# A change to a kernel

A Trainium2 kernel in raw Bass for eight cores. Each change is traced through the code before it is run; then its result is given, and at the end why.

## The inputs

From the reference program:

~~~python
D_MODEL = 1024
BATCH = 8
SEQ = 4096
DEPTH = 2
D_FF = 2816
HEAD_DIM = 64
W_A = 256
A_BLOCKS = 4
A_BLOCK_W = W_A // A_BLOCKS
LRU_C = 8.0
LRU_CONV = 4
N_Q_HEADS = 8
N_KV_HEADS = 2
W_B = N_Q_HEADS * HEAD_DIM
WINDOW = 128
BLK = 128
W_C = 256
C_GROUPS = 4
C_CONV = 31
D_MIX = W_A + W_B + W_C
OFF_LRU_X = 0
OFF_LRU_GATE = OFF_LRU_X + W_A
OFF_Q = OFF_LRU_GATE + W_A
OFF_K = OFF_Q + W_B
OFF_V = OFF_K + N_KV_HEADS * HEAD_DIM
OFF_GLU = OFF_V + N_KV_HEADS * HEAD_DIM
D_IN_PROJ = OFF_GLU + 2 * W_C
NORM_EPS = 1e-6
LN_EPS = 1e-5
NEG_BIG = -1e30
kernel_name = "hymba_style_lru_swa_conformer_macaron"
def setup_inputs(seed: int = 0) -> dict:
    key = jax.random.key(seed)
    ks = iter(jax.random.split(key, 40))
    L = DEPTH
    def nrm(shape, scale):
        return scale * jax.random.normal(next(ks), shape, jnp.float32)
    def gain(shape):
        return 1.0 + 0.05 * jax.random.normal(next(ks), shape, jnp.float32)
    a0 = jax.random.uniform(next(ks), (L, W_A), jnp.float32, minval=0.9, maxval=0.999)
    return {
        "x": jax.random.normal(next(ks), (BATCH, SEQ, D_MODEL), jnp.float32),
        "ffn1_pre_g": gain((L, D_MODEL)),
        "ffn1_w_gu": nrm((L, D_MODEL, 2 * D_FF), D_MODEL ** -0.5),
        "ffn1_w_down": nrm((L, D_FF, D_MODEL), D_FF ** -0.5),
        "ffn1_post_g": gain((L, D_MODEL)),
        "mix_pre_g": gain((L, D_MODEL)),
        "w_in": nrm((L, D_MODEL, D_IN_PROJ), D_MODEL ** -0.5),
        "lru_conv_w": nrm((L, LRU_CONV, W_A), LRU_CONV ** -0.5),
        "lru_conv_b": nrm((L, W_A), 0.02),
        "lru_w_a": nrm((L, A_BLOCKS, A_BLOCK_W, A_BLOCK_W), A_BLOCK_W ** -0.5),
        "lru_b_a": nrm((L, W_A), 0.02),
        "lru_w_x": nrm((L, A_BLOCKS, A_BLOCK_W, A_BLOCK_W), A_BLOCK_W ** -0.5),
        "lru_b_x": nrm((L, W_A), 0.02),
        "lru_lambda": jnp.log(a0) - jnp.log1p(-a0),
        "attn_sinks": nrm((L, N_Q_HEADS), 0.5),
        "conv_w": nrm((L, C_CONV, W_C), C_CONV ** -0.5),
        "conv_b": nrm((L, W_C), 0.02),
        "conv_ln_g": gain((L, W_C)),
        "conv_ln_b": nrm((L, W_C), 0.02),
        "group_g": gain((L, D_MIX)),
        "w_out": nrm((L, D_MIX, D_MODEL), D_MIX ** -0.5),
        "mix_post_g": gain((L, D_MODEL)),
        "ffn2_pre_g": gain((L, D_MODEL)),
        "ffn2_w_gu": nrm((L, D_MODEL, 2 * D_FF), D_MODEL ** -0.5),
        "ffn2_w_down": nrm((L, D_FF, D_MODEL), D_FF ** -0.5),
        "ffn2_post_g": gain((L, D_MODEL)),
    }
~~~

## The kernel

This version passes the check below. Parts that the changes do not touch are left out, as marked.

~~~python
import math
from contextlib import ExitStack
import numpy as np
import concourse.bass as bass
import concourse.mybir as mybir
from concourse.bass_utils import run_bass_kernel_spmd
F32 = mybir.dt.float32
BF16 = mybir.dt.bfloat16
AF = mybir.ActivationFunctionType
ALU = mybir.AluOpType
D = 1024
SEQ = 4096
# ... lines 13 to 15 left out
TCH = 512
NT = TCH // 128
NCH = SEQ // TCH
SLAB = 4096
EPS = 1e-6
LN_EPS = 1e-5
ENGS = ("sp", "act", "dve", "pool", "pe")
class Inst:
    __slots__ = ("eng", "emit", "dma", "seq", "signal", "waits", "snap", "id",
                 "semi", "semv", "prewait")
    def __init__(self, eng, emit, dma):
        self.eng = eng
        self.emit = emit
        self.dma = dma
# ... lines 30 to 61 left out
    free.sort(key=lambda d: -abs(d[0]))
# ... lines 63 to 99 left out
        ok = False
# ... lines 101 to 107 left out
class Prog:
    NDSEM = 8
# ... lines 110 to 119 left out
    def add(self, eng, emit, reads, writes, dma=False):
# ... lines 121 to 142 left out
        for jid in sorted(deps):
            J, raw = deps[jid]
            if J.dma:
# ... lines 146 to 148 left out
                inst.waits.append(J)
# ... lines 150 to 153 left out
            else:
# ... lines 155 to 160 left out
                inst.waits.append(J)
# ... lines 162 to 165 left out
        if dma:
            h = self.dma_hist[eng]
            if len(h) >= self.NDSEM:
                prev = h[len(h) - self.NDSEM]
                prev.signal = True
                inst.prewait = prev
# ... lines 172 to 195 left out
    def emit_all(self, es):
        nc = self.nc
        sems = {}
        for e in ENGS:
# ... lines 200 to 207 left out
            for k in range(nep):
                sems[(e, k)] = es.enter_context(nc.semaphore(f"c_{e}_{k}"))
# ... lines 210 to 213 left out
            if h:
                for k in range(self.NDSEM):
                    sems[(e, "d", k)] = es.enter_context(nc.semaphore(f"d_{e}_{k}"))
        lists = self.lists
        def run(engname, eng):
            for inst in lists[engname]:
                if inst.prewait is not None:
# ... lines 221 to 225 left out
                if inst.dma:
                    bi.then_inc(sems[inst.semi], 16)
                elif inst.signal:
                    bi.then_inc(sems[inst.semi], 1)
        with nc.Block() as block:
# ... lines 231 to 234 left out
            def _(e):
                run("act", e)
            @block.vector
            def _(e):
                run("dve", e)
            @block.gpsimd
            def _(e):
                run("pool", e)
            @block.tensor
            def _(e):
                run("pe", e)
    def act(self, out, in_, func, bias=None, scale=None, accum=None):
        reads = [in_]
        kw = {}
        if bias is not None:
            kw["bias"] = bias
            if not isinstance(bias, (int, float)):
                reads.append(bias)
        if scale is not None:
            kw["scale"] = scale
            if not isinstance(scale, (int, float)):
                reads.append(scale)
        writes = [out]
        if accum is not None:
            kw["accum_out"] = accum
            writes.append(accum)
        return self.add("act", lambda e: e.activation(out, in_, func, **kw), reads, writes)
    def tt(self, eng, out, a, b, op):
        return self.add(eng, lambda e: e.tensor_tensor(out, a, b, op), [a, b], [out])
    def ts(self, eng, out, a, s1, op0, s2=None, op1=None):
        reads = [a]
        if not isinstance(s1, (int, float)):
            reads.append(s1)
        if s2 is not None and not isinstance(s2, (int, float)):
            reads.append(s2)
        if op1 is None:
            return self.add(eng, lambda e: e.tensor_scalar(out, a, s1, None, op0), reads, [out])
        return self.add(eng, lambda e: e.tensor_scalar(out, a, s1, s2, op0, op1), reads, [out])
# ... lines 273 to 278 left out
    def copy(self, eng, out, in_):
        if eng == "act":
            return self.add("act", lambda e: e.activation(out, in_, AF.Copy), [in_], [out])
        return self.add(eng, lambda e: e.tensor_copy(out, in_), [in_], [out])
    def recip(self, out, in_):
        return self.add("dve", lambda e: e.reciprocal(out, in_), [in_], [out])
    def memset(self, eng, out, val):
        return self.add(eng, lambda e: e.memset(out, val), [], [out])
# ... lines 287 to 291 left out
    def dma(self, q, out, in_, **kw):
        return self.add(q, lambda e: e.dma_start(out, in_, **kw), [in_], [out], dma=True)
class Heap:
# ... lines 295 to 306 left out
    def pop(self):
        a = self.a
        top = a[0]
        x = a.pop()
        n = len(a)
        if n:
            i = 0
            while True:
                k = 2 * i + 1
                if k >= n:
                    break
                if k + 1 < n and a[k + 1] < a[k]:
                    k += 1
                if a[k] >= x:
                    break
                a[i] = a[k]
                i = k
            a[i] = x
        return top
# ... lines 326 to 332 left out
        self.turn = 0
# ... lines 334 to 342 left out
        self.turn = None
class V:
# ... lines 345 to 357 left out
    def then(self, g):
        f = self.f
        return V(self.h, g if f is None else (lambda b: g(f(b))))
    def __getitem__(self, k):
        return self.then(lambda b: b[k])
    def rearrange(self, *a, **k):
        return self.then(lambda b: b.rearrange(*a, **k))
    def bitcast(self, d):
        return self.then(lambda b: b.bitcast(d))
def spread(ap, dims):
    return bass.AP(ap.tensor, ap.offset, [list(ap.ap[0])] + dims)
def shape0(x):
    return x.first() if isinstance(x, V) else x
# ... lines 371 to 377 left out
def in_psum(x):
    return shape0(x).tensor.name.startswith("psb")
# ... lines 380 to 387 left out
class Plan:
# ... lines 389 to 391 left out
        self.wr = {}
# ... lines 393 to 396 left out
    def buf(self, pool):
        return V(Buf(pool))
    def put(self, eng, calls, rd, wr, dur, nbytes=0, also=()):
# ... lines 400 to 403 left out
        op.alts = None
        op.id = len(self.ops)
        op.eng = eng
        op.calls = calls
        op.dur = dur
# ... lines 409 to 412 left out
        op.key = self.boost
# ... lines 414 to 463 left out
    def flex(self, *ways):
        alts = []
        for way in ways:
            self.hold = []
            way()
            held, self.hold = self.hold, None
            eng = held[0][0]
            alts.append((eng, [c for h in held for c in h[1]], sum(h[4] for h in held)))
            if len(alts) == 1:
                rd, wr = held[0][2], held[0][3]
        op = self.put(alts[0][0] if len(alts) == 1 else "any", alts[0][1], rd, wr, alts[0][2])
        op.eng = alts[0][0]
        op.alts = {e: (c, d) for e, c, d in alts}
        return op
# ... lines 478 to 483 left out
    def run(self):
# ... lines 485 to 492 left out
        avail = {e: [] for e in ENGS}
        pend = {e: Heap() for e in ENGS}
        free_at = {e: 0.0 for e in ENGS}
# ... lines 496 to 504 left out
        now = 0.0
# ... lines 506 to 508 left out
        while done < len(ops):
            while giving.a and giving.a[0][0] <= now + 1e-9:
                _, _, pool, idx = giving.pop()
# ... lines 512 to 518 left out
            for e in ENGS:
                while free_at[e] <= now + 1e-9:
# ... lines 521 to 527 left out
                    for op in avail[e]:
# ... lines 529 to 531 left out
                        ok = True
                        for h in op.uses:
                            if h.idx is None and h not in op.takes:
                                ok = False
                        want = {}
                        for h in op.takes:
                            p = h.pool
                            if p.fifo and p.turn + want.get(p.name, 0) != h.turn:
                                ok = False
                                break
                            want[p.name] = want.get(p.name, 0) + 1
# ... lines 543 to 548 stand in the diff
                    if best is None:
                        break
                    op = best
                    avail[e].remove(op)
                    if op.alts:
                        for f in op.alts:
                            if f != e and op in avail[f]:
# ... lines 556 to 588 left out
            if done < len(ops):
# ... lines 590 to 593 left out
                if not events.a:
                    raise ValueError("the plan stops: " + str([(e, [o.id for o in avail[e]][:5]) for e in ENGS]))
                now = events.pop()
        self.order = order
        self.span = max(op.fin for op in ops)
        for op in order:
            for name, args, kw in op.calls:
                call = PROG_CALLS[name]
                call(self.P, *[place(x) for x in args], **{k: place(x) for k, x in kw.items()})
    def act(self, out, in_, func, bias=None, scale=None, accum=None):
        rd = [in_]
        wr = [out]
        kw = {}
        n = width(in_)
        dur = (n + (203 if in_psum(in_) else 238)) / 1200.0
        for k, x in (("bias", bias), ("scale", scale)):
            if x is None:
                continue
            kw[k] = x
            if not isinstance(x, (int, float)):
                rd.append(x)
                dur += 0.08
        if accum is not None:
            kw["accum"] = accum
            wr.append(accum)
            dur += 0.19
# ... lines 620 to 626 stand in the diff
        n = width(out)
# ... lines 628 to 641 stand in the diff
        if eng == "act":
            dur = (n + (203 if in_psum(in_) else 238)) / 1200.0
        elif eng == "dve":
            two = not in_psum(in_) or shape0(in_).dtype == BF16
            dur = (n / (2 if two else 1) + 151) / 960.0
        else:
            dur = (n * 1.6 + 100) / 1000.0
        return self.put(eng, [("copy", (eng, out, in_), {})], [in_], [out], dur)
    def recip(self, out, in_):
        return self.put("dve", [("recip", (out, in_), {})], [in_], [out], 0.18)
# ... lines 652 to 658 stand in the diff
        rd, wr, calls = [], list(ahead), []
        dur = 0.0
        for out, lhsT, rhs, start, stop in group:
            rd += [lhsT, rhs]
            wr.append(out)
            calls.append(("mm", (out, lhsT, rhs, start, stop), {}))
            c = max(width(rhs), 140) / 2400.0 + 0.0027
            dur += c * (4 if shape0(rhs).dtype == F32 else 1)
        return self.put("pe", calls, rd, wr, dur, also=also)
    def trs(self, group, ident):
        rd, wr, calls = [ident], [], []
# ... lines 670 to 674 left out
    def dma(self, out, in_, also=(), **kw):
        o = shape0(out)
        n = 1
        for d in o.ap:
            n *= d[1]
        n *= max(mybir.dt.size(o.dtype), mybir.dt.size(shape0(in_).dtype))
        return self.put("sp", [("dma", ("sp", out, in_), kw)], [in_], [out], DMA_ISSUE, nbytes=n, also=also)
# ... lines 682 to 708 left out
for _n, _w in [("g1", 8), ("gm", 8), ("g2", 8), ("gg", 8), ("lcw", 8), ("lcb", 2), ("ba", 2),
               ("bx", 2), ("lam", 2), ("c1", 2), ("c2", 2), ("hba", 2), ("hbx", 2), ("ccw", 62), ("ccb", 2),
               ("lng", 2), ("lnb", 2), ("snk", 8), ("esnk", 8)]:
    PC[_n] = (_o, _w)
    _o += _w
NPAR = _o
# ... lines 715 to 720 stand in the diff
    R = Plan(P)
    dr = {}
    x_d = nc.dram_tensor("x", [SEQ, D], F32, kind="ExternalInput").ap()
# ... lines 724 to 729 stand in the diff
            for s in range(ns):
                scr[(nm, l, s)] = nc.dram_tensor(f"scr_{nm}_{l}_{s}", [128, SLAB], BF16, kind="Internal").ap()
    with ExitStack() as es:
        def sb(name, shape, dt):
            return es.enter_context(nc.sbuf_tensor(name, shape, dt))
        def pool(name, n, shape, dt, fifo=False):
            return Pool(name, [sb(f"{name}{i}", shape, dt)[:] for i in range(n)], fifo)
        XR = [sb(f"xres{i}", [128, NT, D], F32) for i in range(2)]
        XNTS = [sb(f"xnT{i}", [128, 8, TCH], BF16) for i in range(2)]
# ... lines 739 to 765 stand in the diff
        MSK = sb("msk", [128, 2, 128], BF16)
        SM = sb("small", [128, 256], F32)
        BANKS = [es.enter_context(nc.psum_tensor(f"psb{i}", [128, 512], F32))[:] for i in range(8)]
# ... lines 769 to 784 stand in the diff
            if c + n > 256:
                c = 0
            smc[0] = c + n
            return SM[:, c:c + n]
        def par(l, name, i=0, n=1):
            o, w = PC[name]
            return PAR[:, l, o + i:o + i + n]
# ... lines 792 to 798 left out
        def load_cols(dst, vec, ncols):
            src = bass.AP(vec.tensor, vec.offset, [[1, 128], [128, ncols]])
            R.dma(dst, src, allow_slow_non_contiguous=True)
        def prep(l, first):
# ... lines 803 to 812 left out
            for nm, key, K in (("lcw", "lru_conv_w", 4), ("ccw", "conv_w", 31)):
                v = dr[key][l]
                for cc in range(2):
                    src = bass.AP(v.tensor, v.offset + cc * 128, [[1, 128], [256, K]])
# ... lines 817 to 819 left out
            t1 = small(2)
            R.act(t1, par(l, "lam", 0, 2), AF.Exp, scale=-1.0)
            t2 = small(2)
            R.act(t2, t1, AF.Ln, bias=1.0)
            R.ts("dve", par(l, "c1", 0, 2), t2, -8.0, ALU.mult)
            R.ts("dve", par(l, "c2", 0, 2), t2, -16.0, ALU.mult)
# ... lines 826 to 903 stand in the diff
            if nm in ("win", "wout"):
                h = R.buf(mring)
            elif (nm, l, s) not in made:
                return convert(nm, l, s).rearrange("p (a b) -> p a b", a=8)
            else:
# ... lines 909 to 923 stand in the diff
        def sigm(out, in_, scale=-1.0, bias=None):
# ... lines 925 to 932 stand in the diff
            rs = small()
            power(rs, ss, EPS)
            R.flex(lambda: R.act(xb, xt, AF.Copy, scale=rs), lambda: R.ts("dve", xb, xt, rs, ALU.mult),
                   lambda: R.ts("pool", xb, xt, rs, ALU.mult))
            p = R.buf(pt).bitcast(BF16)
            R.trs([(p[:, k * 128:(k + 1) * 128], xb[:, k * 128:(k + 1) * 128]) for k in range(8)], IDB[:])
            o = xnt[:, :, t * 128:(t + 1) * 128]
            i = p.rearrange("p (k c) -> p k c", k=8)
            R.flex(lambda: R.copy("act", o, i), lambda: R.copy("dve", o, i))
# ... lines 942 to 946 left out
        def evict(bank, gp, hh, sscale):
            tm = R.buf(tmpool)
            ss = small()
# ... lines 950 to 952 left out
        def residual(xr, t, parts, eps):
# ... lines 954 to 957 left out
            R.act(rs, rs, AF.Exp, scale=-0.5)
            for hh, tm in ((0, tm0), (1, tm1)):
                xv = xr[:, t, hh * 512:(hh + 1) * 512]
                def one(xv=xv, tm=tm):
                    R.stt("dve", xv, tm, rs, xv, ALU.mult, ALU.add)
                def two(xv=xv, tm=tm):
# ... lines 964 to 976 stand in the diff
                    j = 2 * s + jj
                    pg, pu = R.buf(pf), R.buf(pf)
                    R.mms([(pg, w[:, kc, jj * 128:(jj + 1) * 128], xnt[:, kc, :], kc == 0, kc == 7)
                           for kc in range(8)], (pu,), (HT[:, j, :],))
                    R.mms([(pu, w[:, kc, 256 + jj * 128:256 + (jj + 1) * 128], xnt[:, kc, :], kc == 0, kc == 7)
                           for kc in range(8)])
# ... lines 983 to 992 left out
            for hh in range(2):
                banks = [R.buf(pf) for _ in range(NT)]
                for g, nj in GROUPS:
                    w = load(dk, l, hh * 3 + g)
                    for t in range(NT):
                        R.mms([(banks[t], HT[:, g * 8 + jl, t * 128:(t + 1) * 128], w[:, jl, :],
                                g == 0 and jl == 0, g * 8 + jl == NJ - 1) for jl in range(nj)])
                        if g == 2:
# ... lines 1001 to 1016 stand in the diff
            b = R.buf(pm)
            proj(w2, 0, b)
            R.copy("act", KT[:, 128:128 + TCH], b)
            b = R.buf(pm)
            R.mms([(b[:, t * 128:(t + 1) * 128], xnt[:, kc, t * 128:(t + 1) * 128], w2[:, kc, 128:256],
                    kc == 0, kc == 7) for t in range(NT) for kc in range(8)])
# ... lines 1023 to 1035 left out
                R.copy("act", QT[:, cq, :], b)
            w0 = load("win", l, 0)
            for cc in range(2):
                b = R.buf(pm)
                proj(w0, cc * 128, b)
                R.copy("act", LX[:, cc, 3:3 + TCH], b)
            for cc in range(2):
# ... lines 1043 to 1052 stand in the diff
                for k in range(1, 31):
# ... lines 1054 to 1060 stand in the diff
                    qv = QT[prt, :, blk * 128:(blk + 1) * 128]
                    group = [(sc.rearrange("p (h q) -> p h q", h=4), KT[prt, 128 + blk * 128:256 + blk * 128], qv,
                              True, False), (sc, IDB[:], spread(MSK[:, 0, :], [[0, 4], [1, 128]]), False, True)]
                    if prev:
                        sp = R.buf(pm)
                        group += [(sp.rearrange("p (h q) -> p h q", h=4), KT[prt, blk * 128:128 + blk * 128], qv,
                                   True, False), (sp, IDB[:], spread(MSK[:, 1, :], [[0, 4], [1, 128]]), False, True)]
                    R.mms(group, (sp,) if prev else ())
                    ptb = R.buf(ptpool)
                    R.act(ptb[:, 0:512], sc, AF.Exp, scale=0.125)
                    if prev:
                        R.act(ptb[:, 512:1024], sp, AF.Exp, scale=0.125)
                    po = R.buf(pm)
                    group = []
                    for hh in range(4):
                        o = po[:, hh * 65:(hh + 1) * 65]
                        if prev:
                            group.append((o, ptb[:, 512 + hh * 128:512 + (hh + 1) * 128], VA[:, blk, g, :], True, False))
# ... lines 1079 to 1088 left out
                ss = small()
                R.act(ybn, yb, AF.Square, scale=512.0 ** -0.5, accum=ss)
                rs = small()
                power(rs, ss, EPS)
                R.ts("dve", ybn, yb, rs, ALU.mult)
                p = R.buf(pt).bitcast(BF16)
# ... lines 1095 to 1163 stand in the diff
                parts = []
                for hh in range(2):
                    b = R.buf(pm)
                    R.mms([(b, YT[:, dc, t * 128:(t + 1) * 128], wo[hh][:, dc, :], dc == 0, dc == 7)
# ... lines 1168 to 1211 stand in the diff
    build.plan = R
    return nc
_CACHE = {}
def kernel(**inputs):
    if "nc" not in _CACHE:
        _CACHE["nc"] = build()
# ... lines 1218 to 1227 left out
~~~

## The check

Each version is built for the chip and then run in the instruction-level simulator with its race detector on. The run must end, and the outputs must be finite and agree with the reference within bounds. A version can fail by a data race, a semaphore race, a deadlock, NaN or inf, wrong values, a read of memory that it has not written, or a refusal by the build. The simulator fills memory that was never written with NaN and refuses most reads of bytes that still belong to an earlier tile.

## Change 1, to the kernel above

~~~diff
--- before.py
+++ after.py
@@ -543,6 +543,11 @@
                             if len(p.free) < want[p.name]:
                                 ok = False
                                 break
+                        if ok and op.alts:
+                            for f, (_, d) in op.alts.items():
+                                if f != e and max(free_at[f], now) + d < now + op.alts[e][1] - 1e-9 and \
+                                        not any(o.rank + o.key > op.rank + op.key for o in avail[f] if o is not op):
+                                    ok = False
                         if ok:
                             best = op
                             bk = k
@@ -620,7 +625,7 @@
         return self.put("act", [("act", (out, in_, func), kw)], rd, wr, dur)
     def tt(self, eng, out, a, b, op):
         n = width(out)
-        dur = (n + 151) / 960.0 if eng == "dve" else (n * 2.45 + 60) / 1000.0
+        dur = (n + 151) / 960.0 if eng == "dve" else (n * 2.55 + 60) / 1000.0
         return self.put(eng, [("tt", (eng, out, a, b, op), {})], [a, b], [out], dur)
     def ts(self, eng, out, a, s1, op0, s2=None, op1=None):
         rd = [a] + [s for s in (s1, s2) if s is not None and not isinstance(s, (int, float))]
@@ -628,14 +633,16 @@
         if eng == "dve":
             dur = (n / (1 if in_psum(a) else 2) + 128 + 65 * (len(rd) - 1)) / 960.0
         else:
-            dur = (n * 1.3 + 100) / 1000.0
+            dur = (n * 2.29 + 640) / 1000.0
         return self.put(eng, [("ts", (eng, out, a, s1, op0, s2, op1), {})], rd, [out], dur)
     def stt(self, eng, out, in0, scalar, in1, op0, op1):
         rd = [in0, in1]
         if not isinstance(scalar, (int, float)):
             rd.append(scalar)
         n = width(out)
-        dur = (n + 204) / 960.0 if eng == "dve" else (n * 2.45 + 100) / 1000.0
+        dur = (n + 204) / 960.0
+        if not in_psum(in0) and shape0(in0).dtype == F32 and not in_psum(in1):
+            dur *= 1.5
         return self.put(eng, [("stt", (eng, out, in0, scalar, in1, op0, op1), {})], rd, [out], dur)
     def copy(self, eng, out, in_):
         n = width(out)
@@ -652,7 +659,7 @@
     def memset(self, eng, out, val):
         return self.put(eng, [("memset", (eng, out, val), {})], [], [out], 0.3)
     def scan(self, out, a, u, h0):
-        return self.put("dve", [("scan", (out, a, u, h0), {})], [a, u, h0], [out], 1.27)
+        return self.put("dve", [("scan", (out, a, u, h0), {})], [a, u, h0], [out], 1.54)
     def select(self, out, in_, pat, cmp, fill, base, mult):
         return self.put("pool", [("select", (out, in_, pat, cmp, fill, base, mult), {})], [in_], [out], 0.7)
     def mms(self, group, also=(), ahead=()):
@@ -715,6 +722,8 @@
 GROUPS = ((0, 8), (1, 8), (2, 6))
 NRING = 5
 NMIX = 2
+NMT = 9
+NST = 3
 def build(nch=NCH):
     nc = bass.Bass("TRN2", target_bir_lowering=False, dynamic_dma_scratch_size=512)
     P = Prog(nc)
@@ -724,6 +733,8 @@
     for n in WNAMES:
         dr[n] = nc.dram_tensor(n, list(WSHAPES[n]), F32, kind="ExternalInput").ap()
     out_d = nc.dram_tensor("out", [SEQ, D], F32, kind="ExternalOutput").ap()
+    xmid = {(c, t): nc.dram_tensor(f"xmid_{c}_{t}", [128, D], F32, kind="Internal").ap()
+            for c in range(nch) for t in range(NT)}
     scr = {}
     for l in range(2):
         for nm, ns in (("gu1", 11), ("dn1", 6), ("win", 4), ("wout", 2), ("gu2", 11), ("dn2", 6)):
@@ -739,27 +750,30 @@
         HT = sb("hT", [128, NJ, TCH], BF16)
         ring = pool("ring", NRING, [128, SLAB], BF16, True)
         mring = pool("mring", NMIX, [128, SLAB], BF16, True)
-        gpool = pool("gpost", 2, [128, D], F32)
+        stpool = pool("stg", NST, [128, D], F32, True)
+        gpool = pool("gpost", 2, [128, D], F32, True)
+        bgpool = pool("bgo", 2, [128, D], BF16)
         tmpool = pool("tm", 10, [128, 512], F32)
         xnpool = pool("xnb", 2, [128, D], BF16)
         ptpool = pool("ptb", 2, [128, 1024], BF16)
-        ybpool = pool("yb", 2, [128, 512], F32)
+        mtpool = pool("mt", NMT, [128, 512], F32)
         ybnpool = pool("ybn", 1, [128, 512], BF16)
-        MF = sb("mf", [128, 16, 512], F32)
+        GATE = sb("gate", [128, 2, TCH], F32)
+        YC = sb("yc", [128, 2, TCH], F32)
         QT = sb("qT", [128, 4, TCH], BF16)
         XCB = sb("xcb", [128, 2, TCH], BF16)
         KT = sb("kT", [128, 128 + TCH], BF16)
         VA = sb("va", [128, NT + 1, 2, 65], BF16)
         LX = sb("lx", [128, 2, 3 + TCH], BF16)
         CIN = sb("cin", [128, 2, 30 + TCH], BF16)
-        KH = [sb(f"kh{l}", [128, 128], BF16) for l in range(2)]
-        VH = [sb(f"vh{l}", [128, 2, 65], BF16) for l in range(2)]
-        LH = [sb(f"lh{l}", [128, 2, 3], BF16) for l in range(2)]
-        CH = [sb(f"ch{l}", [128, 2, 30], BF16) for l in range(2)]
-        HST = [sb(f"hst{l}", [128, 2], F32) for l in range(2)]
-        WA = [sb(f"wa{l}", [128, 2, 128], BF16) for l in range(2)]
-        WX = [sb(f"wx{l}", [128, 2, 128], BF16) for l in range(2)]
-        DG = [sb(f"diag{l}", [128, 8, 128], BF16) for l in range(2)]
+        KH = sb("kh", [128, 128], BF16)
+        VH = sb("vh", [128, 2, 65], BF16)
+        LH = sb("lh", [128, 2, 3], BF16)
+        CH = sb("ch", [128, 2, 30], BF16)
+        HST = sb("hst", [128, 2], F32)
+        WA = sb("wa", [128, 2, 128], BF16)
+        WX = sb("wx", [128, 2, 128], BF16)
+        DG = sb("diag", [128, 8, 128], BF16)
         PAR = sb("par", [128, 2, NPAR], F32)
         IDB = sb("identb", [128, 128], BF16)
         ONES = sb("ones32", [128, 128], F32)
@@ -769,16 +783,7 @@
         pf = Pool("pf", BANKS[0:4], True)
         pm = Pool("pm", BANKS[4:7])
         pt = Pool("pt", BANKS[7:8])
-        IDF = MF[:, 0, 0:128]
-        GATE = MF[:, 0:2, :]
-        XC = MF[:, 2:4, :]
-        IG = MF[:, 4:6, :]
-        RT = MF[:, 6:8, :]
-        AA = MF[:, 8:10, :]
-        YC = MF[:, 10:12, :]
-        SQ = MF[:, 12:14, :]
-        MEAN = MF[:, 14, :]
-        VAR = MF[:, 15, :]
+        IDF = GATE[:, 0, 0:128]
         smc = [0]
         def small(n=1):
             c = smc[0]
@@ -826,78 +831,71 @@
             R.act(par(l, "esnk", 0, 8), par(l, "snk", 0, 8), AF.Exp)
             R.ts("dve", par(l, "hba", 0, 2), par(l, "ba", 0, 2), -1.0, ALU.mult)
             R.ts("dve", par(l, "hbx", 0, 2), par(l, "bx", 0, 2), -1.0, ALU.mult)
-            for t in (KH[l], VH[l], LH[l], CH[l], HST[l]):
+        def start_layer(l):
+            for t in (KH, VH, LH, CH, HST):
                 R.memset("pool", t[:], 0.0)
             for wt, key in ((WA, "lru_w_a"), (WX, "lru_w_x")):
-                stg = SQ[:, 0, 0:256].rearrange("p (c q) -> p c q", c=2)
+                stg = R.buf(mtpool)[:, 0:256].rearrange("p (c q) -> p c q", c=2)
                 R.memset("dve", stg, 0.0)
                 for cc in range(2):
                     for hh in range(2):
                         R.dma(stg[hh * 64:(hh + 1) * 64, cc, hh * 64:(hh + 1) * 64], dr[key][l][2 * cc + hh])
-                R.copy("dve", wt[l][:], stg)
+                R.copy("dve", wt[:], stg)
             for k in range(8):
-                R.ts("dve", DG[l][:, k, :], IDB[:], par(l, "lcw", k), ALU.mult)
+                R.ts("dve", DG[:, k, :], IDB[:], par(l, "lcw", k), ALU.mult)
         made = set()
         turn = [0]
         def cast(out, in_, gain):
-            turn[0] += 1
-            if turn[0] % 2:
-                R.act(out, in_, AF.Copy, scale=gain)
-            elif gain is None:
-                R.copy("dve", out, in_)
+            if gain is None:
+                R.flex(lambda: R.act(out, in_, AF.Copy), lambda: R.copy("dve", out, in_))
             else:
-                R.ts("dve", out, in_, gain, ALU.mult)
+                R.flex(lambda: R.act(out, in_, AF.Copy, scale=gain), lambda: R.ts("dve", out, in_, gain, ALU.mult))
         SRC = {"gu1": ("ffn1_w_gu", "g1"), "gu2": ("ffn2_w_gu", "g2"), "dn1": ("ffn1_w_down", None),
                "dn2": ("ffn2_w_down", None), "win": ("w_in", "gm"), "wout": ("w_out", "gg")}
         def used(nm, s):
             if nm.startswith("dn"):
                 return GROUPS[s % 3][1] * 512
+            if (nm, s) == ("win", 3):
+                return 2048
             return SLAB
-        def convert(nm, l, s):
+        def convert(nm, l, s, back=False):
             key, gname = SRC[nm]
             w = dr[key][l]
-            h = R.buf(ring)
-            for half in range(2):
-                st = R.buf(ring)
-                f = st.bitcast(F32)
+            dn = nm.startswith("dn")
+            n_in = 256 if (nm, s) == ("win", 3) else 512
+            nk = GROUPS[s % 3][1] if dn else 8
+            h = None if back else R.buf(ring)
+            for k0 in range(0, nk, 2):
+                f = R.buf(stpool)
+                o4 = R.buf(bgpool)[:, 0:2 * n_in] if back else h[:, k0 * n_in:(k0 + 2) * n_in]
+                also = () if back else (h,)
                 if nm.startswith("gu"):
                     for u in range(2):
                         c0 = u * DFF + s * 256
-                        src = w.rearrange("(k p) c -> p k c", p=128)[:, half * 4:half * 4 + 4, c0:c0 + 256]
-                        R.dma(f.rearrange("p (k u c) -> p k u c", k=4, u=2)[:, :, u, :], src, also=(h,))
-                    for k in range(4):
-                        kc = half * 4 + k
-                        cast(h[:, kc * 512:(kc + 1) * 512], f[:, k * 512:(k + 1) * 512], par(l, gname, kc))
-                elif nm.startswith("dn"):
+                        src = w.rearrange("(k p) c -> p k c", p=128)[:, k0:k0 + 2, c0:c0 + 256]
+                        R.dma(f.rearrange("p (k u c) -> p k u c", k=2, u=2)[:, :, u, :], src, also=also)
+                elif dn:
                     hh, g = s // 3, s % 3
-                    nj = GROUPS[g][1] // 2
-                    j0 = g * 8 + half * nj
-                    src = w.rearrange("(j p) c -> p j c", p=128)[:, j0:j0 + nj, hh * 512:(hh + 1) * 512]
-                    R.dma(f[:, 0:nj * 512].rearrange("p (j c) -> p j c", j=nj), src, also=(h,))
-                    q = nj * 256
-                    for i in range(2):
-                        cast(h[:, (half * 2 + i) * q:(half * 2 + i + 1) * q], f[:, i * q:(i + 1) * q], None)
+                    src = w.rearrange("(j p) c -> p j c", p=128)[:, g * 8 + k0:g * 8 + k0 + 2, hh * 512:(hh + 1) * 512]
+                    R.dma(f.rearrange("p (j c) -> p j c", j=2), src, also=also)
                 else:
-                    n = 256 if (nm, s) == ("win", 3) else 512
-                    src = w.rearrange("(k p) c -> p k c", p=128)[:, half * 4:half * 4 + 4, s * 512:s * 512 + n]
-                    R.dma(f[:, 0:4 * n].rearrange("p (k c) -> p k c", k=4), src, also=(h,))
-                    for k in range(4):
-                        kc = half * 4 + k
-                        g = par(l, gname, kc)
-                        o = h[:, kc * 512:kc * 512 + n]
-                        i = f[:, k * n:(k + 1) * n]
-                        if (nm, s) == ("win", 1):
-                            o = o.rearrange("p (c h d) -> p c h d", c=4, h=2)
-                            i = i.rearrange("p (h c d) -> p c h d", h=2, c=4)
-                            for hd in range(2):
-                                cast(o[:, :, hd, :], i[:, :, hd, :], g)
-                        else:
-                            cast(o, i, g)
-            if (nm, s) == ("win", 3):
-                for kc in range(8):
-                    R.memset("pool", h[:, kc * 512 + 256:(kc + 1) * 512], 0.0)
-            n = used(nm, s)
-            R.dma(scr[(nm, l, s)][:, 0:n], h[:, 0:n])
+                    src = w.rearrange("(k p) c -> p k c", p=128)[:, k0:k0 + 2, s * 512:s * 512 + n_in]
+                    R.dma(f[:, 0:2 * n_in].rearrange("p (k c) -> p k c", k=2), src, also=also)
+                for k in range(2):
+                    g = None if gname is None else par(l, gname, k0 + k)
+                    o = o4[:, k * n_in:(k + 1) * n_in]
+                    i = f[:, k * n_in:(k + 1) * n_in]
+                    if (nm, s) == ("win", 1):
+                        o = o.rearrange("p (c h d) -> p c h d", c=4, h=2)
+                        i = i.rearrange("p (h c d) -> p c h d", h=2, c=4)
+                        for hd in range(2):
+                            cast(o[:, :, hd, :], i[:, :, hd, :], g)
+                    else:
+                        cast(o, i, g)
+                if back:
+                    R.dma(scr[(nm, l, s)][:, k0 * n_in:(k0 + 2) * n_in], o4)
+            if not back:
+                R.dma(scr[(nm, l, s)][:, 0:nk * 512], h[:, 0:nk * 512])
             made.add((nm, l, s))
             return h
         def load(nm, l, s):
@@ -909,15 +907,26 @@
                 h = R.buf(ring)
             n = used(nm, s)
             R.dma(h[:, 0:n], scr[(nm, l, s)][:, 0:n])
+            if (nm, s) == ("win", 3):
+                h = h[:, 0:n]
             return h.rearrange("p (a b) -> p a b", a=8)
-        def load_x(c):
+        def x_rows(l, c, t):
+            r0 = c * TCH + t * 128
+            return x_d[r0:r0 + 128, :] if l == 0 else xmid[(c, t)]
+        def load_x(v):
+            l, c = divmod(v, nch)
             for t in range(NT):
-                r0 = c * TCH + t * 128
-                R.dma(XR[c % 2][:, t, :], x_d[r0:r0 + 128, :])
-        def store_x(c):
+                R.dma(XR[v % 2][:, t, :], x_rows(l, c, t))
+        def store_x(v, t):
+            l, c = divmod(v, nch)
+            r0 = c * TCH + t * 128
+            R.dma(out_d[r0:r0 + 128, :] if l == 1 else xmid[(c, t)], XR[v % 2][:, t, :])
+        def first_norms(v):
+            l, c = divmod(v, nch)
             for t in range(NT):
-                r0 = c * TCH + t * 128
-                R.dma(out_d[r0:r0 + 128, :], XR[c % 2][:, t, :])
+                xt = R.buf(stpool)
+                R.dma(xt, x_rows(l, c, t))
+                prenorm(xt, XNTS[v % 2], t)
         def power(out, in_, eps):
             R.act(out, in_, AF.Ln, bias=eps)
             R.act(out, out, AF.Exp, scale=-0.5)
@@ -925,8 +934,7 @@
             R.act(out, in_, AF.Exp, scale=scale, bias=bias)
             R.act(out, out, AF.Ln, bias=1.0)
             R.act(out, out, AF.Exp, scale=-1.0)
-        def prenorm(xr, xnt, t):
-            xt = xr[:, t, :]
+        def prenorm(xt, xnt, t):
             xb = R.buf(xnpool)
             ss = small()
             R.act(xb, xt, AF.Square, scale=1.0 / 32.0, accum=ss)
@@ -964,13 +972,11 @@
                     R.ts("pool", tm, tm, rs, ALU.mult)
                     R.tt("pool", xv, tm, xv, ALU.add)
                 R.flex(one, two)
-        def ffn(c, l, which, do_pre, has_next):
-            sid = c % 2
+        def ffn(v, which):
+            l, c = divmod(v, nch)
+            sid = v % 2
             xr, xnt = XR[sid], XNTS[sid]
             gk, dk = ("gu1", "dn1") if which == 1 else ("gu2", "dn2")
-            if do_pre:
-                for t in range(NT):
-                    prenorm(xr, xnt, t)
             for s in range(11):
                 w = load(gk, l, s)
                 for jj in range(2):
@@ -1001,16 +1007,19 @@
                             parts[t][hh] = evict(banks[t], gp, hh, 1.0 / 16.0)
                             if hh == 1:
                                 residual(xr, t, parts[t], 4.0 * EPS)
-                                if has_next:
-                                    prenorm(xr, xnt, t)
-        def mixer(c, l):
-            sid = c % 2
+                                if which == 1:
+                                    prenorm(xr[:, t, :], xnt, t)
+                                else:
+                                    store_x(v, t)
+        def mixer(v):
+            l, c = divmod(v, nch)
+            sid = v % 2
             xr, xnt = XR[sid], XNTS[sid]
             YT = xnt
-            R.copy("pool", KT[:, 0:128], KH[l][:])
-            R.copy("pool", VA[:, 0, :, :], VH[l][:])
-            R.copy("pool", LX[:, :, 0:3], LH[l][:])
-            R.copy("pool", CIN[:, :, 0:30], CH[l][:])
+            R.copy("pool", KT[:, 0:128], KH[:])
+            R.copy("pool", VA[:, 0, :, :], VH[:])
+            R.copy("pool", LX[:, :, 0:3], LH[:])
+            R.copy("pool", CIN[:, :, 0:30], CH[:])
             def proj(w, o, bank, also=()):
                 R.mms([(bank, w[:, kc, o:o + 128], xnt[:, kc, :], kc == 0, kc == 7) for kc in range(8)], also)
             w2 = load("win", l, 2)
@@ -1043,10 +1052,10 @@
                 b = R.buf(pm)
                 proj(w0, 256 + cc * 128, b)
                 R.copy("act", GATE[:, cc, :], b)
-            R.copy("pool", KH[l][:], KT[:, TCH:TCH + 128])
-            R.copy("pool", VH[l][:], VA[:, NT, :, :])
-            R.copy("pool", LH[l][:], LX[:, :, TCH:TCH + 3])
-            R.copy("pool", CH[l][:], CIN[:, :, TCH:TCH + 30])
+            R.copy("pool", KH[:], KT[:, TCH:TCH + 128])
+            R.copy("pool", VH[:], VA[:, NT, :, :])
+            R.copy("act", LH[:], LX[:, :, TCH:TCH + 3])
+            R.copy("pool", CH[:], CIN[:, :, TCH:TCH + 30])
             for cc in range(2):
                 acc = YC[:, cc, :]
                 R.ts("dve", acc, CIN[:, cc, 0:TCH], par(l, "ccw", cc * 31), ALU.mult, par(l, "ccb", cc), ALU.add)
@@ -1054,7 +1063,7 @@
                     R.stt("dve", acc, CIN[:, cc, k:k + TCH], par(l, "ccw", cc * 31 + k), acc, ALU.mult, ALU.add)
             for blk in range(NT):
                 prev = (c * NT + blk) > 0
-                yb = R.buf(ybpool)
+                yb = R.buf(mtpool)
                 for g in range(2):
                     prt = slice(g * 64, (g + 1) * 64)
                     sc = R.buf(pm)
@@ -1095,69 +1104,69 @@
                 R.trs([(p[:, q * 128:(q + 1) * 128], ybn[:, q * 128:(q + 1) * 128]) for q in range(4)], IDB[:])
                 R.copy("dve", YT[:, 2:6, blk * 128:(blk + 1) * 128],
                        p[:, 0:512].rearrange("p (k c) -> p k c", k=4))
+            sqs = []
             for cc in range(2):
                 b = R.buf(pm)
-                R.mms([(b, DG[l][:, cc * 4 + k, :], LX[:, cc, k:k + TCH], k == 0, k == 3) for k in range(4)])
+                R.mms([(b, DG[:, cc * 4 + k, :], LX[:, cc, k:k + TCH], k == 0, k == 3) for k in range(4)])
+                xc, ig, rt, aa = (R.buf(mtpool) for _ in range(4))
                 R.act(XCB[:, cc, :], b, AF.Identity, bias=par(l, "lcb", cc))
-                R.act(XC[:, cc, :], b, AF.Identity, bias=par(l, "lcb", cc))
-            for cc in range(2):
+                R.act(xc, b, AF.Identity, bias=par(l, "lcb", cc))
                 br, bi = R.buf(pm), R.buf(pm)
-                R.mms([(br, WA[l][:, cc, :], XCB[:, cc, :], True, True)], (bi,))
-                R.mms([(bi, WX[l][:, cc, :], XCB[:, cc, :], True, True)])
-                R.act(RT[:, cc, :], br, AF.Exp, scale=-1.0, bias=par(l, "hba", cc))
-                R.act(IG[:, cc, :], bi, AF.Exp, scale=-1.0, bias=par(l, "hbx", cc))
-            for t in (RT, IG):
-                R.act(t, t, AF.Ln, bias=1.0)
-                R.act(t, t, AF.Exp, scale=-1.0)
-            R.tt("dve", IG, IG, XC, ALU.mult)
-            for cc in range(2):
-                R.act(AA[:, cc, :], RT[:, cc, :], AF.Exp, scale=par(l, "c1", cc))
-                R.act(RT[:, cc, :], RT[:, cc, :], AF.Exp, scale=par(l, "c2", cc))
-            R.act(RT, RT, AF.Ln, scale=-1.0, bias=1.0)
-            R.act(RT, RT, AF.Exp, scale=0.5)
-            R.tt("dve", IG, IG, RT, ALU.mult)
-            H = XC
-            for cc in range(2):
-                h0 = HST[l][:, cc:cc + 1]
-                R.scan(H[:, cc, :], AA[:, cc, :], IG[:, cc, :], h0)
-                R.copy("pool", h0, H[:, cc, TCH - 1:TCH])
-            W = RT
-            R.act(W, GATE, AF.Square)
-            R.ts("dve", W, W, 0.044715, ALU.mult, 1.0, ALU.add)
-            R.tt("dve", W, W, GATE, ALU.mult)
-            sigm(W, W, -1.5957691216057308)
-            R.tt("dve", GATE, W, GATE, ALU.mult)
-            R.tt("dve", GATE, GATE, H, ALU.mult)
-            sq = IG
-            R.act(sq, GATE, AF.Square)
-            R.tt("pool", sq[:, 0, :], sq[:, 0, :], sq[:, 1, :], ALU.add)
+                R.mms([(br, WA[:, cc, :], XCB[:, cc, :], True, True)], (bi,))
+                R.mms([(bi, WX[:, cc, :], XCB[:, cc, :], True, True)])
+                sigm(rt, br, -1.0, par(l, "hba", cc))
+                sigm(ig, bi, -1.0, par(l, "hbx", cc))
+                R.flex(lambda: R.tt("dve", ig, ig, xc, ALU.mult), lambda: R.tt("pool", ig, ig, xc, ALU.mult))
+                R.act(aa, rt, AF.Exp, scale=par(l, "c1", cc))
+                R.act(rt, rt, AF.Exp, scale=par(l, "c2", cc))
+                R.act(rt, rt, AF.Ln, scale=-1.0, bias=1.0)
+                R.act(rt, rt, AF.Exp, scale=0.5)
+                R.flex(lambda: R.tt("dve", ig, ig, rt, ALU.mult), lambda: R.tt("pool", ig, ig, rt, ALU.mult))
+                h0 = HST[:, cc:cc + 1]
+                R.scan(xc, aa, ig, h0)
+                R.copy("pool", h0, xc[:, TCH - 1:TCH])
+                gt = GATE[:, cc, :]
+                w = rt
+                R.act(w, gt, AF.Square)
+                R.ts("dve", w, w, 0.044715, ALU.mult, 1.0, ALU.add)
+                R.flex(lambda: R.tt("dve", w, w, gt, ALU.mult), lambda: R.tt("pool", w, w, gt, ALU.mult))
+                sigm(w, w, -1.5957691216057308)
+                R.flex(lambda: R.tt("dve", gt, w, gt, ALU.mult), lambda: R.tt("pool", gt, w, gt, ALU.mult))
+                R.flex(lambda: R.tt("dve", gt, gt, xc, ALU.mult), lambda: R.tt("pool", gt, gt, xc, ALU.mult))
+                R.act(ig, gt, AF.Square)
+                sqs.append(ig)
+            def mean_of(a, c_):
+                R.flex(lambda: R.tt("pool", a, a, c_, ALU.add), lambda: R.tt("dve", a, a, c_, ALU.add))
+                b = R.buf(pm)
+                R.mms([(b, ONES[:], a, True, True)])
+                return b
+            b = mean_of(*sqs)
+            power(sqs[0], b, EPS)
+            R.tt("dve", YT[:, 0:2, :], GATE[:], sqs[0].then(lambda a: spread(a, [[0, 2], [1, TCH]])), ALU.mult)
+            s0, s1, mean = (R.buf(mtpool) for _ in range(3))
+            for cc, s in ((0, s0), (1, s1)):
+                R.act(s, YC[:, cc, :], AF.Square)
+            R.flex(lambda: R.tt("pool", mean, YC[:, 0, :], YC[:, 1, :], ALU.add),
+                   lambda: R.tt("dve", mean, YC[:, 0, :], YC[:, 1, :], ALU.add))
             b = R.buf(pm)
-            R.mms([(b, ONES[:], sq[:, 0, :], True, True)])
-            power(AA[:, 0, :], b, EPS)
-            R.tt("dve", YT[:, 0:2, :], GATE, spread(AA[:, 0, :], [[0, 2], [1, TCH]]), ALU.mult)
-            R.act(SQ, YC, AF.Square)
-            R.tt("pool", MEAN, YC[:, 0, :], YC[:, 1, :], ALU.add)
-            b = R.buf(pm)
-            R.mms([(b, ONES[:], MEAN, True, True)])
-            R.act(VAR, b, AF.Square)
-            R.act(MEAN, b, AF.Identity)
-            R.tt("pool", SQ[:, 0, :], SQ[:, 0, :], SQ[:, 1, :], ALU.add)
-            b = R.buf(pm)
-            R.mms([(b, ONES[:], SQ[:, 0, :], True, True)])
-            R.tt("dve", VAR, b, VAR, ALU.subtract)
-            power(VAR, VAR, LN_EPS)
-            R.tt("dve", YC, YC, spread(MEAN, [[0, 2], [1, TCH]]), ALU.subtract)
-            R.tt("dve", YC, YC, spread(VAR, [[0, 2], [1, TCH]]), ALU.mult)
-            for cc in range(2):
-                R.act(YC[:, cc, :], YC[:, cc, :], AF.Identity, scale=par(l, "lng", cc), bias=par(l, "lnb", cc))
-            sigm(SQ, YC)
-            R.tt("dve", YC, SQ, YC, ALU.mult)
-            R.act(SQ, YC, AF.Square)
-            R.tt("pool", SQ[:, 0, :], SQ[:, 0, :], SQ[:, 1, :], ALU.add)
-            b = R.buf(pm)
-            R.mms([(b, ONES[:], SQ[:, 0, :], True, True)])
-            power(VAR, b, EPS)
-            R.tt("dve", YT[:, 6:8, :], YC, spread(VAR, [[0, 2], [1, TCH]]), ALU.mult)
+            R.mms([(b, ONES[:], mean, True, True)])
+            R.act(mean, b, AF.Identity)
+            b = mean_of(s0, s1)
+            R.act(s1, mean, AF.Square)
+            R.tt("dve", s1, b, s1, ALU.subtract)
+            power(s1, s1, LN_EPS)
+            R.tt("dve", YC[:], YC[:], mean.then(lambda a: spread(a, [[0, 2], [1, TCH]])), ALU.subtract)
+            R.tt("dve", YC[:], YC[:], s1.then(lambda a: spread(a, [[0, 2], [1, TCH]])), ALU.mult)
+            sqs = []
+            for cc, s in ((0, s0), (1, s1)):
+                y = YC[:, cc, :]
+                R.act(y, y, AF.Identity, scale=par(l, "lng", cc), bias=par(l, "lnb", cc))
+                sigm(s, y)
+                R.flex(lambda: R.tt("dve", y, s, y, ALU.mult), lambda: R.tt("pool", y, s, y, ALU.mult))
+                R.act(s, y, AF.Square)
+            b = mean_of(s0, s1)
+            power(s0, b, EPS)
+            R.tt("dve", YT[:, 6:8, :], YC[:], s0.then(lambda a: spread(a, [[0, 2], [1, TCH]])), ALU.mult)
             wo = [load("wout", l, 0), load("wout", l, 1)]
             gp = gains("mix_post_g", l)
             for t in range(NT):
@@ -1168,44 +1177,43 @@
                            for dc in range(8)])
                     parts.append(evict(b, gp, hh, 1.0 / 32.0))
                 residual(xr, t, parts, EPS)
-                prenorm(xr, xnt, t)
-        def convert_mix(l):
-            for s in (2, 3, 1, 0):
-                convert("win", l, s)
-            for s in range(2):
-                convert("wout", l, s)
+                prenorm(xr[:, t, :], xnt, t)
+        MIX = [("win", s) for s in (2, 3, 1, 0)] + [("wout", s) for s in range(2)]
+        REST = [("gu1", s) for s in range(11)] + [("dn1", s) for s in range(6)] + MIX + \
+            [("gu2", s) for s in range(11)] + [("dn2", s) for s in range(6)]
+        late = list(REST)
+        nv = 2 * nch
+        def some(n):
+            for _ in range(min(n, len(late))):
+                nm, s = late.pop(0)
+                convert(nm, 1, s, True)
         prep(0, True)
+        first_norms(0)
         load_x(0)
-        ffn_first = True
-        for p in range(nch // 2):
-            a, b = 2 * p, 2 * p + 1
-            ffn(a, 0, 1, True, True)
-            if p == 0:
+        for v in range(nv + 1):
+            if v < nv:
+                ffn(v, 1)
+            if v == 0:
                 R.memset("pool", VA[:], 1.0)
                 prep(0, False)
                 prep(1, True)
                 prep(1, False)
-                convert_mix(0)
-                load_x(b)
-            mixer(a, 0)
-            ffn(b, 0, 1, True, True)
-            mixer(b, 0)
-            ffn(a, 0, 2, False, True)
-            ffn(b, 0, 2, False, True)
-            ffn(a, 1, 1, False, True)
-            if p == 0:
-                convert_mix(1)
-            mixer(a, 1)
-            ffn(b, 1, 1, False, True)
-            mixer(b, 1)
-            ffn(a, 1, 2, False, False)
-            store_x(a)
-            if p + 1 < nch // 2:
-                load_x(a + 2)
-            ffn(b, 1, 2, False, False)
-            store_x(b)
-            if p + 1 < nch // 2:
-                load_x(b + 2)
+                for nm, s in MIX:
+                    convert(nm, 0, s, True)
+            if v >= 1:
+                ffn(v - 1, 2)
+                if v + 1 < nv:
+                    first_norms(v + 1)
+                    load_x(v + 1)
+            elif nv > 1:
+                first_norms(1)
+                load_x(1)
+            if v < nv:
+                if v % nch == 0:
+                    start_layer(v // nch)
+                mixer(v)
+            if v >= 1:
+                some(8)
         R.run()
         P.add("pool", lambda e: e.memset(SM[:, 0:1], 0.0), [out_d[:, :]], [SM[:, 0:1]])
         P.emit_all(es)
~~~

### Trace

1. The diff, in order.
 - `Plan.run`: an op with `alts` is skipped on engine e when another engine would finish it sooner.
 - `tt`, `ts`, `stt`, `scan`: planner durations only.
 - Constants `NMT = 9`, `NST = 3`; new DRAM `xmid`, one [128, 1024] F32 tensor per (chunk, t).
 - SBUF: new `stpool`, `bgpool`, `mtpool`, `GATE`, `YC`. Removed are `ybpool` and `MF`; `KH` to `DG` go from two copies to one. `gpool` becomes fifo. `IDF` moves to `GATE`.
 - `prep` loses the state setup, which becomes `start_layer(l)`.
 - `cast` uses `flex`; `convert` stages two k-blocks at a time and gains `back`. `("win", 3)` shrinks to 2048 columns.
 - `load_x`, `store_x` and `first_norms` are indexed by v over both layers. `prenorm` takes a row tile. `ffn` and `mixer` take v.
 - The mixer's LRU and norm parts use `mtpool` slots and `mean_of`.
 - The driver loops over v = 0..16 with `some(8)`.

2. `flex` condition. Could both engines refuse an op for ever? Engine f blocks e only if max(free_at[f], now) + d is strictly below now + e's duration. When both are free, only the slower one is refused. When f is busy, its free time is an event and the clock moves there. The new test alone gives no standing refusal.

3. Layer order. Chunk v = 8 has l = 1, c = 0. `mixer(7)` is added at v = 7 and `start_layer(1)` at v = 8, so resetting the single `KH`, `VH`, `LH`, `CH`, `HST` falls between layers. At v = 1 `load_x(2)` follows `ffn(0, 2)`, the last user of `XR[0]`. At v = 7 `load_x(8)` reads `xmid[(0, t)]`, written by `store_x(0, t)` at v = 1. At v = 15 `load_x(16)` is skipped by `if v + 1 < nv`, and v = 16 runs only `ffn(15, 2)`. Each value is produced earlier in program order.

4. Are all layer 1 slabs made? `REST` has 11 + 6 + 6 + 11 + 6 = 40 entries. `some(8)` at v = 1..5 consumes 40, and the first layer 1 load is at v = 8. For layer 0, `MIX` is converted at v = 0 before `mixer(0)`, and other slabs convert at first load. No load precedes its writer.

5. Slab layout. For gu, `f` holds 2 × 512 floats = 1024, the width of a `stpool` tile, and `o4` fills 1024 bf16. For a dn group of six, k0 = 0, 2, 4 writes columns 0..3071, and `used` gives 6 × 512 = 3072. For `("win", 3)`, four pieces of 512 columns make 2048; the load reads 2048 and splits it as 8 × 256. Slab 3 starts at column 1536 of 1792, so 256 columns exist. All bytes read are written.

6. Mixer values. `ig` carries the input gate times `xc`, then times the square-root term; `scan` writes `xc`, and `HST` takes its last column. `rt` becomes `w` only after its last use in `ig`. The LayerNorm keeps the mean in `mean`, and `s1` becomes the variance from `b` minus mean squared. The arithmetic agrees with the removed block. The Pool alternatives touch SBUF tiles only.

7. Could non-fifo pools stop the plan? `first_norms(v + 1)` can reach its transpose before `ffn(v - 1, 2)` has finished with the same `XNTS`. `pt` has one bank, and the copy out of it must wait for those reads. If the transpose were placed before the last `pt` use of `mixer(v - 1)`, the plan would stop. The dependency and rank lines are left out, so this stays possible only.

8. Space. The large buffers nearly fill a partition, so the tensors are added in bytes per partition for the new version:
 - `XR` 2 × 4 × 1024 × 4 = 32768; `XNTS` 16384; `HT` 22 × 512 × 2 = 22528. Running total 71680.
 - `ring` 5 × 8192 = 40960; `mring` 16384. Total 129024.
 - `stg` 3 × 4096 = 12288; `gpost` 8192; `bgo` 4096. Total 153600.
 - `tm` 20480; `xnb` 4096; `ptb` 4096; `mt` 9 × 2048 = 18432; `ybn` 1024. Total 201728.
 - `GATE` 4096; `YC` 4096; `QT` 4096; `XCB` 2048. Total 216064.
 - `KT` 1280; `VA` 1300; `LX` 2060; `CIN` 2168. Total 222872.
 - `KH` 256, `VH` 260, `LH` 12, `CH` 120, `HST` 8, `WA` 512, `WX` 512, `DG` 2048: 3728. Total 226600.
 - `PAR`: the printed widths sum to 140, so 2 × 140 × 4 = 1120 at least. `IDB` 256, `ONES` 512, `MSK` 512, `SM` 1024. Total 230024.

9. The same sum for the passing version checks the method. It lacks `stg`, `bgo`, `mt`, `GATE` and `YC` (12288 + 4096 + 18432 + 8192 = 43008). It has `yb` 4096, `MF` 16 × 512 × 4 = 32768, and a second 3728 of per-layer state. That gives 230024 − 43008 + 40592 = 227608, so the change adds 2416 bytes.

10. The limit. The Trainium skill's SBUF page gives 224 KiB active per partition on trn2, 229376 bytes, from which a DMA-descriptor scratch is taken. Its usual 16 KiB would refuse even the old version. The code passes `dynamic_dma_scratch_size=512`; reading that as the reserve leaves 228864. The old 227608 fits with 1256 bytes spare. The new 230024 exceeds that by 1160 bytes, and exceeds the full 229376 by 648 bytes with no scratch at all. Alignment padding could only raise it.

11. Could lifetimes hide the excess? `sb` enters each tensor in the one `ExitStack`, and `pool` calls `sb` for every slot, so all are live together. `BANKS` is PSUM and does not count. No printed line shares these bytes; the aliases through `MF` are the ones removed.

12. Weighing. The order of layers, slab layouts and mixer arithmetic hold as printed. The `pt` stop is possible but rests on left-out planner lines, and `R.run()` comes after allocation. The SBUF sum is over on every schedule and is met first, while `build` enters its tensors. The forecast is that the build refuses the kernel for lack of SBUF space.

Verdict before the run: the build refuses it (chance of passing: 7 in 100).

### Result

The version was refused by the build.

~~~text
AssertionError: ran out of SBUF while allocating tensor msk (dt.bfloat16[128, 2, 128]); need 512B, have 96B (base=229248, top=229344)
  line 1225, in kernel: _CACHE["nc"] = build()
  line 780, in build: MSK = sb("msk", [128, 2, 128], BF16)
  line 745, in sb: return es.enter_context(nc.sbuf_tensor(name, shape, dt))
~~~

## Trying a fix

Steps 8 to 11 found it. `msk` needs 512 bytes with 96 left below top 229344, and `small` adds 1024, so 1440 must go. `NST = 3` gave `stg` 12288. No printed user of `stpool` needs a third tile at once, so one 4096-byte slot can go.

~~~diff
--- before.py
+++ after.py
@@ -724,5 +724,5 @@
 NMIX = 2
 NMT = 9
-NST = 3
+NST = 2
 def build(nch=NCH):
     nc = bass.Bass("TRN2", target_bir_lowering=False, dynamic_dma_scratch_size=512)
~~~

With `msk` and `small` the allocation would end at 229248 + 512 + 1024 = 230784. Less 4096 it ends at 226688, which is 2656 below the top. `stpool` is fifo, and `convert` and `first_norms` each finish a tile without asking for a second, so two slots cannot deadlock on each other. What remains is the stop of step 7 over `pt`, and `xnpool` beside it, which the refusal hid and which rests on left-out planner lines. Chance of passing: 70 in 100.

The patched version was refused by the build.

~~~text
ValueError: the plan stops: [('sp', [1556, 1557, 1560, 1561, 1564]), ('act', [959, 987]), ('dve', []), ('pool', []), ('pe', [898, 911, 918, 931, 938])]
  line 1225, in kernel: _CACHE["nc"] = build()
  line 1217, in build: R.run()
  line 600, in run: raise ValueError("the plan stops: " + str([(e, [o.id for o in avail[e]][:5]) for e in ENGS]))
~~~

### A second try, on top of the first

The first fault is gone: allocation ended, and `R.run()` now stops as step 7 feared, but in other pools. Counting back from the spacing of the `pe` ids, `act` 959 and 987 are likely the first writes of `ig` for both `cc`. They need `mtpool` slots, while `xc`, `rt`, `aa` of both `cc` and `s0`, `s1`, `mean` fill its nine. Both `bi` then hold two of `pm`'s three banks. Likely the sum over the squares ran first and holds the third. Its reader needs `mean`, whose product waits for a bank, so nothing ends. The change's move from `MF` to `mtpool` set it off. The pools need turns in program order. The same slip stands in `xnpool` and `pt`, where `first_norms(v + 1)` can overtake `mixer(v - 1)`, and `ybnpool` must then follow `pt`.

~~~diff
--- before.py
+++ after.py
@@ -755,8 +755,8 @@
         bgpool = pool("bgo", 2, [128, D], BF16)
         tmpool = pool("tm", 10, [128, 512], F32)
-        xnpool = pool("xnb", 2, [128, D], BF16)
+        xnpool = pool("xnb", 2, [128, D], BF16, True)
         ptpool = pool("ptb", 2, [128, 1024], BF16)
-        mtpool = pool("mt", NMT, [128, 512], F32)
-        ybnpool = pool("ybn", 1, [128, 512], BF16)
+        mtpool = pool("mt", NMT, [128, 512], F32, True)
+        ybnpool = pool("ybn", 1, [128, 512], BF16, True)
         GATE = sb("gate", [128, 2, TCH], F32)
         YC = sb("yc", [128, 2, TCH], F32)
@@ -782,6 +782,6 @@
         BANKS = [es.enter_context(nc.psum_tensor(f"psb{i}", [128, 512], F32))[:] for i in range(8)]
         pf = Pool("pf", BANKS[0:4], True)
-        pm = Pool("pm", BANKS[4:7])
-        pt = Pool("pt", BANKS[7:8])
+        pm = Pool("pm", BANKS[4:7], True)
+        pt = Pool("pt", BANKS[7:8], True)
         IDF = GATE[:, 0, 0:128]
         smc = [0]
~~~

With turns, no later tile can hold a slot that an earlier one needs. In program order at most five `mtpool` tiles and two `pm` banks are live, so the oldest unfinished op can go on. Space is unchanged. The risks are that turns are set in left-out lines, likely at the first write, that `ptpool`, `tmpool` and `bgpool` stay unordered, and that the simulator has not yet run the new data flow. The odds favour a pass. Chance of passing: 77 in 100.

The patched version passed the check.

The run confirms that the patch cures both faults for the check; it was not run on a chip. That `ig`, `bi` and the squares' sum formed the stop was inferred from op ids and left-out planner lines, and stays unproven. The patch likely adds more order than needed: it gives up out-of-turn use of five pools and one staging slot. No run tested a hunk of the second try alone. `ptpool`, `tmpool` and `bgpool` stay unordered.

## Why change 1 failed

Two rules decide the case. All SBUF tensors entered in one `ExitStack` are live together, and their sum, together with the DMA-descriptor scratch, padding and whatever else is reserved below them, must stay under the allocator's top, a value that comes from the message. The Trainium skill's 224 KiB lies 32 bytes above it. The excess comes from the staging pools: `stg` and `bgo` add 16384 bytes. Replacing `MF` and `yb` with `mt`, `GATE` and `YC` frees 10240, and the single copy of the layer state frees 3728, which leaves the 2416 bytes of step 9.

The second rule is the planner's: a slot is held until its last reader has run, so ops that hold slots of one pool and wait for another can close a circle. With turns, a later tile cannot take a slot ahead of an earlier one. The fixed slices of `MF` took no slots, which kept the LRU and norm scratch out of such a circle.

On a chip. The build refuses this version, so no program exists and nothing reaches a chip.

The trace in hindsight. Steps 8 to 11 decided the first refusal, and they hold. The recount gives 230024 in all and 228488 before `MSK`. The message's base is 760 higher, which padding, a `PAR` wider than the 1120 bytes counted as a minimum and the scratch may explain; step 8 gave unpadded bytes and step 10 noted padding. Step 10's limit of 228864 was a reading of the scratch argument, and the message does not say where the scratch is counted.

Step 7 asked the right question about pools without turns, and a stop did follow once the space was found. It looked at `pt` only and did not follow `mtpool` and `pm` together. Whether `pt` alone would have stopped a later chunk is open, since the patched version gave turns to it in the same try. Its plan ended without a stop.

To carry over. When a change regroups scratch buffers in a kernel that nearly fills SBUF, add up all simultaneously live tensors in bytes per partition, pool slots included, and compare with the limit before studying the schedule. Then, where fixed slices have become pool slots, look for ops that hold a slot of one pool while they wait for another.
